# A change to a kernel

A Trainium2 kernel in Tile. Each change is traced through the code before it is run; then its result is given, and at the end why.

## The inputs

From the reference program:

~~~python
D_MODEL = 1024
BATCH = 1
SEQ = 256
DEPTH = 2
GRID_W = 64
ROPE_THETA = 10000.0
EPS = 1e-6
Q_BLOCK = 128
MLA_HEADS = 8
MLA_Q_LORA = 256
MLA_KV_LORA = 128
MLA_NOPE = 64
MLA_ROPE = 32
MLA_V = 64
MLA_QK = MLA_NOPE + MLA_ROPE
GQA_HEADS = 8
GQA_KV_HEADS = 2
GQA_HEAD_DIM = 64
POOL_WINDOWS = (2, 4, 8, 16)
POOL_GROUPS = 4
POOL_GROUP = 128
POOL_WIDTH = POOL_GROUPS * POOL_GROUP
N_BRANCH = 3
MLA_OUT = MLA_HEADS * MLA_V
GQA_OUT = GQA_HEADS * GQA_HEAD_DIM
D_FF = 2816
CONV_W = 3
IN_SIZES = (MLA_Q_LORA, MLA_KV_LORA, MLA_ROPE,
            GQA_HEADS * GQA_HEAD_DIM, GQA_KV_HEADS * GQA_HEAD_DIM, GQA_KV_HEADS * GQA_HEAD_DIM,
            POOL_WIDTH, N_BRANCH * D_MODEL)
IN_WIDTH = (MLA_Q_LORA + MLA_KV_LORA + MLA_ROPE
            + (GQA_HEADS + 2 * GQA_KV_HEADS) * GQA_HEAD_DIM
            + POOL_WIDTH + N_BRANCH * D_MODEL)
PLE_DIM = 256
HEAD_DIM = 64
DIFF_HEADS = 4
DSA_HEADS = 8
IDX_HEADS = 8
IDX_DIM = 64
TOPK_MAX = 256
N_GROUPS = 4
D_EXPERT = 256
def setup_inputs(seed=0):
    out = dict(first_inputs(seed))
    for name, value in second_inputs(seed + 1).items():
        if name != "x":
            out[name + "_2"] = value
    return out
def setup_inputs(seed=0):
    import zlib
    import numpy as np
    out = dict(_drawn_inputs(seed))
    spreads = {}
    factors = {'mla_q_norm_g': 2.944,
     'mla_q_head_g': 2.921,
     'mla_k_head_g': 2.713,
     'gqa_q_head_g': 3.018,
     'gqa_k_head_g': 2.96,
     'ffn_conv_b': 2.801,
     'diff_subln_g_2': 8.0,
     'ln1_g_2': 2.866,
     'ln1_b_2': 2.937,
     'b_route_group_2': 8.0,
     'b_route_expert_2': 8.0,
     'ln2_g_2': 3.539,
     'ln2_b_2': 3.038}
    for name, (base, spread) in spreads.items():
        noise = np.random.default_rng([zlib.crc32(name.encode()), seed]).standard_normal(out[name].shape)
        drawn = base * np.exp(spread * noise) if base else spread * noise
        out[name] = __import__('jax').numpy.asarray(drawn.astype(out[name].dtype))
    for name, factor in factors.items():
        out[name] = (out[name] * factor).astype(out[name].dtype)
    return out
~~~

## The kernel

This version passes the check below. Parts that the changes do not touch are left out, as marked.

~~~python
import math
from contextlib import ExitStack, nullcontext
import numpy as np
import concourse.bass as bass
import concourse.tile as tile
from concourse import mybir
F32 = mybir.dt.float32
F32R = mybir.dt.float32r
I32 = mybir.dt.int32
AF = mybir.ActivationFunctionType
ALU = mybir.AluOpType
AX = mybir.AxisListType
PSUM = bass.MemoryType.PSUM
P = 128
S = 256
# ... lines 16 to 22 left out
CAP = 32
# ... lines 24 to 27 left out
T_AN, T_FN, T_PS, T_CW, T_CB, T_QN, T_KVN, T_SUB, T_LG, T_LB = 0, 8, 16, 20, 152, 196, 198, 199, 200, 208
# ... lines 29 to 43 left out
class Merge:
# ... lines 45 to 47 left out
    def gate(self, b, cb):
        def f():
            net = self.net
            g = self.g[b, cb] = net.big([P, 4, S], name="gate")
# ... lines 52 to 55 left out
    def add(self, b, cb):
        def f():
# ... lines 58 to 60 left out
            first, last = b == self.order[0], b == self.order[-1]
            if first:
                self.m[cb] = net.big([P, 4, S], name="m")
            if last and self.parts is None:
                self.parts = net.new_h()
            def done(j, ps):
                g = self.g[b, cb][:, 2 * j:2 * j + 2]
                m = self.m[cb][:, 2 * j:2 * j + 2]
                if first:
                    nc.vector.scalar_tensor_tensor(m, g, 1.0, ps, op0=ALU.add, op1=ALU.mult)
                    return
                u = net.t2([P, 2, S])
                nc.vector.scalar_tensor_tensor(u, g, 1.0, ps, op0=ALU.add, op1=ALU.mult)
                nc.gpsimd.tensor_add(m, m, u)
                if last:
# ... lines 76 to 80 left out
class Net:
    def __init__(self, ctx, tc, ins, out, ring=6, hl=4, nb4=13, dbg=None):
        self.tc, self.nc, self.i, self.out, self.dbg = tc, tc.nc, ins, out, dbg or {}
        pool = lambda name, bufs, **k: ctx.enter_context(tc.tile_pool(name=name, bufs=bufs, **k))
        self.cp = pool("cp", 1)
        self.ring = pool("ring", ring)
        self.hl = pool("hl", hl)
        self.b4 = pool("b4", nb4)
# ... lines 89 to 91 left out
        self.acc = pool("acc", 4, space=PSUM)
# ... lines 93 to 99 left out
    def nm(self, s):
        self.n += 1
        return f"{s}_{self.n}"
    def big(self, shape, dt=F32, name="b"):
        return self.b4.tile(shape, dt, tag="b4", name=self.nm(name))
    def tmp(self, tag, shape, dt=F32, bufs=None):
        return self.tp.tile(shape, dt, tag=tag, name=self.nm(tag), **({"bufs": bufs} if bufs else {}))
# ... lines 107 to 112 left out
    def pacc(self):
        return self.acc.tile([P, 512], F32, tag="acc", name=self.nm("acc"))
    def pw(self):
        return self.w.tile([P, 512], F32, tag="w", name=self.nm("w"))
    def load_raw(self, src, shape):
        t = self.ring.tile([P, 2048], F32, tag="ring", name=self.nm("ring"))
# ... lines 119 to 131 left out
        at = (l * cols + c0) * rows + k0 * P * n
# ... lines 133 to 140 left out
    def unit(self, src):
# ... lines 142 to 145 left out
        step = -(-a // -(-a * per // 1024))
        for k in range(0, a, step):
            m = min(step, a - k)
# ... lines 149 to 153 left out
    def mm3(self, out, a, b, start, stop):
        mm = self.nc.tensor.matmul
        mm(out, a[0], b[0], start=start, stop=False)
        mm(out, a[0], b[1], start=False, stop=False)
        mm(out, a[1], b[0], start=False, stop=stop)
# ... lines 159 to 162 left out
    def proj_tok(self, xs, w, nk, c0, n, done):
        acc = [self.pacc() for _ in range(2)]
        step = min(4, nk)
        for k0 in range(0, nk, step):
            u = self.unit((w, k0, step, c0, n))
            for t in range(2):
                for k in range(step):
                    self.mm3(acc[t][:, :n], xs(k0 + k, t), u[k], k0 + k == 0, k0 + k == nk - 1)
        self.flush()
        for t in range(2):
            done(t, acc[t])
    def proj_feat(self, x, w, nk, c0, done):
        n = 2048 // nk
        for c in range(0, 512, n):
            u = self.unit((w, 0, nk, c0 + c, n))
            for j in range(n // 256):
                ps = self.pacc()
# ... lines 180 to 182 left out
    def feat_pair(self, ps, x, u, c, cut=1):
        n = S // cut
        for t in range(cut):
            for f in range(2):
                for k in range(len(u)):
                    wt = [part[:, c + f * P:c + (f + 1) * P] for part in u[k]]
                    self.mm3(ps[:, f * S + t * n:f * S + (t + 1) * n], wt, [v[:, t * n:(t + 1) * n] for v in x(k)],
                             k == 0, k == len(u) - 1)
    def proj_full(self, xs, srcs, nu, done):
        acc = [[self.pacc() for _ in range(2)] for _ in range(2)]
        for i in range(nu - 2):
            self.full_step(acc, xs, srcs, [i], nu)
        self.full_step(acc, xs, srcs, [nu - 2, nu - 1], nu)
        for t in range(2):
            for c in range(2):
                done(t, c, acc[t][c])
    def full_step(self, acc, xs, srcs, steps, nu):
        us = [self.unit(srcs(i)) for i in steps]
        for t in range(2):
            for i, u in zip(steps, us):
                for c in range(2):
                    for k in range(2):
                        wt = [part[:, c * 512:(c + 1) * 512] for part in u[k]]
                        self.mm3(acc[t][c], xs(2 * i + k, t), wt, i == 0 and k == 0, i == nu - 1 and k == 1)
    def to_parts(self, hh, ll, ps, scale=None):
        nc = self.nc
        if scale is None:
# ... lines 210 to 222 left out
    def transpose_x(self, src, gcol=None):
        nc = self.nc
        hh, ll = self.new_h()
        for t in range(2):
            sl = slice(t * P, (t + 1) * P)
            for j in range(2):
                ps = self.pw().rearrange("p (a b) -> p a b", a=4)
# ... lines 230 to 232 left out
                if gcol is None:
# ... lines 234 to 238 left out
    def rms_transpose(self, gcol):
        nc = self.nc
        xn = []
        for t in range(2):
# ... lines 243 to 247 left out
            with self.tc.issue_after(self.last_pow) if t else nullcontext():
                nc.gpsimd.tensor_scalar(rs, ss[:, 0:1], ss[:, 1:2], D * EPS, op0=ALU.add, op1=ALU.add)
            self.last_pow = nc.gpsimd.tensor_tensor(rs, rs, self.half[:, :1], op=ALU.pow).ins
            v = self.big([P, D], name="xn")
# ... lines 252 to 278 left out
    def softmax_T(self, lq, rk, scale, mask=None):
        nc = self.nc
        ps = self.pw()
        nk = [P, S] if mask is not None else [S, S]
# ... lines 283 to 289 left out
        if mask is None:
# ... lines 291 to 293 left out
        else:
            src = self.t2([P, 512])
            for t in range(2):
                sl = slice(off[t], off[t] + nk[t])
                nc.vector.tensor_tensor_reduce(src[:, sl], ps[:, sl], mask[:, sl], 1.0, -3e38, ALU.add, ALU.max,
                                               mx[:, t:t + 1])
            nc.vector.tensor_scalar(nm, mx, -scale, None, op0=ALU.mult)
        for t in range(2):
            sl = slice(off[t], off[t] + nk[t])
            sc = scale if mask is not None else scale[:, t:t + 1]
# ... lines 304 to 312 left out
    def probs_T(self, pr, causal):
        nc = self.nc
        ps = self.pw()
# ... lines 316 to 328 left out
    def rsqrt(self, dst, src, eps):
        nc = self.nc
        nc.gpsimd.tensor_scalar(dst, src, eps, None, op0=ALU.add)
# ... lines 332 to 338 left out
    def pair_out(self, pts, vs, causal, hh, ll):
        nc = self.nc
        ps = self.pw()
# ... lines 342 to 350 left out
    def weave(*gens):
        seqs = [list(g) for g in gens]
        order = sorted(((i + 0.5) / len(s), n, i) for n, s in enumerate(seqs) for i in range(len(s)))
        for _, n, i in order:
            seqs[n][i]()
    def first_layer(self, l):
# ... lines 357 to 371 left out
        with self.tc.issue_after(self.last_pow):
# ... lines 373 to 380 left out
        def rope(dst, src, tab, t, nh, half, bt, add):
# ... lines 382 to 386 left out
            add(dst, dst, bt)
# ... lines 388 to 390 left out
        pq, pkv = self.pw(), self.pw()
# ... lines 392 to 410 left out
        cH = self.big([P, 3, S], F32R, "cH")
        cL = self.big([P, 3, S], F32R, "cL")
# ... lines 413 to 418 left out
        gqT = self.big([P, 4, S], name="gqT")
# ... lines 420 to 426 left out
        def gqa_q(t, ps):
# ... lines 428 to 438 left out
            def f():
                tr = self.pw()
# ... lines 441 to 444 left out
        def gqa_kv(t, ps):
# ... lines 446 to 455 left out
            def f():
                tr = self.pw()
# ... lines 458 to 464 left out
        qT = [self.big([96, 4, S], name="qT") for _ in range(2)]
        kT = [self.big([96, 4, S], name="kT") for _ in range(2)]
        vm = self.big([P, 2, 8, 64], name="vm")
        def head_T(dst, src, t):
            def f():
                tr = self.pw()
# ... lines 471 to 484 left out
        def kv_half(t, hf, ps):
# ... lines 486 to 490 left out
            nc.vector.tensor_scalar(s4, s4, ss[:, t, 2:3], 96 * EPS, op0=ALU.add, op1=ALU.add)
# ... lines 492 to 497 left out
        def up(w, nk, k0, n, fn):
            u = self.unit((w, 0, nk, 0, 2 * n))
            acc = {}
            for t in range(2):
                for hf in range(2):
                    ps = acc[t, hf] = self.pacc()
# ... lines 504 to 507 left out
            for (t, hf), ps in acc.items():
# ... lines 509 to 511 left out
        pa = self.big([P, 4, 272], name="pa")
# ... lines 513 to 518 left out
        def pool_branch():
            po.extend(self.big([P, 4, S], F32R, "po") for _ in range(2))
            pb = self.big([P, 4, 272], name="pb")
            pc = self.big([P, 3, 272], name="pc")
            add = nc.gpsimd.tensor_add
            add(pb[:, :, 1:272], pa[:, :, 0:271], pa[:, :, 1:272])
            add(pc[:, :, 2:271], pb[:, 1:, 1:270], pb[:, 1:, 3:272])
            add(pb[:, 2:, 4:269], pc[:, 1:, 2:267], pc[:, 1:, 6:271])
            add(pc[:, 2:, 8:265], pb[:, 3:, 4:261], pb[:, 3:, 12:269])
# ... lines 528 to 534 left out
            for j in range(2):
                ps = self.pw()
# ... lines 537 to 565 left out
        def alloc(parts, name):
            return lambda: parts.extend(self.big([P, 4, S], F32R, name) for _ in range(2))
# ... lines 568 to 573 left out
        self.weave([alloc(og, "og")] + [gqa_head(h) for h in range(8)],
                   [mg.gate(2, 1), pool_branch, mg.gate(1, 0), mg.add(2, 0), mg.add(2, 1)])
        self.weave([alloc(om, "om")] + [mla_head(h) for h in range(8)],
                   [mg.gate(1, 1), mg.add(1, 0), mg.add(1, 1), mg.gate(0, 0), mg.gate(0, 1)])
        mg.add(0, 0)()
        mg.add(0, 1)()
# ... lines 580 to 584 left out
    def residual(self, mh, ml, w, alpha):
        nc = self.nc
        def done(t, cb, ps):
            xv = self.x[:, t, cb * 512:(cb + 1) * 512]
            if alpha is None:
                nc.vector.tensor_add(xv, xv, ps)
            else:
                nc.vector.scalar_tensor_tensor(xv, xv, alpha, ps, op0=ALU.mult, op1=ALU.add)
        self.proj_full(lambda k, t: (mh[:, k, t * P:(t + 1) * P], ml[:, k, t * P:(t + 1) * P]),
                       lambda u: (w, 2 * u, 2, 0, D), 4, done)
    def ffn(self, l):
# ... lines 596 to 601 left out
        acc = [[self.pacc() for _ in range(2)] for _ in range(2)]
        parts = {}
        def up(j):
            ps = []
            for g in range(2):
                u = self.unit((w_up, 0, 8, g * DFF + j * 256, 256))
                ps.append(self.pw())
                self.feat_pair(ps[g], lambda k: (hh[:, k], ll[:, k]), u, 0)
            cv = [self.t2([P, 2, S]) for _ in range(2)]
            for g in range(2):
# ... lines 612 to 616 left out
                for f in range(2):
                    o, u = cv[g][:, f], ps[g][:, f * S:(f + 1) * S]
                    nc.vector.scalar_tensor_tensor(o[:, 1:], u[:, :S - 1], tap(0, f), o[:, 1:], op0=ALU.mult, op1=ALU.add)
                    nc.vector.scalar_tensor_tensor(o[:, :S - 1], u[:, 1:], tap(2, f), o[:, :S - 1], op0=ALU.mult,
                                                   op1=ALU.add)
            nc.scalar.activation(cv[0], cv[0], AF.Silu)
            nc.gpsimd.tensor_mul(cv[0], cv[0], cv[1])
            a = self.big([P, 2, 2, S], F32R, "a")
            nc.scalar.copy(a[:, 0], cv[0])
            self.mark = nc.vector.tensor_sub(a[:, 1], cv[0], a[:, 0].bitcast(F32)).ins
            parts[j] = a
        def down(*js):
# ... lines 629 to 631 left out
            self.full_step(acc, xs, lambda j: (w_dn, 2 * j, 2, 0, D), js, nb)
        for j in range(nb):
            up(j)
            if 0 < j < nb - 1:
                down(j - 1)
        down(nb - 2, nb - 1)
        for t in range(2):
            for cb in range(2):
                xv = self.x[:, t, cb * 512:(cb + 1) * 512]
                nc.vector.tensor_add(xv, xv, acc[t][cb])
# ... lines 642 to 648 left out
    def rotations(self):
# ... lines 650 to 653 left out
        with self.tc.issue_after(self.mark):
# ... lines 655 to 659 left out
        nc.vector.tensor_scalar(k, a, 1 / (2 * math.pi), magic, op0=ALU.mult, op1=ALU.add)
        nc.vector.tensor_scalar(k, k, -magic, None, op0=ALU.add)
        c1 = 6.28125
        c2 = float(np.float32(2 * math.pi - c1).view(np.int32) & ~0xFFF)
        c2 = float(np.array(int(c2), np.int32).view(np.float32))
        c3 = 2 * math.pi - c1 - c2
        for cc in (c1, c2, c3):
            nc.vector.scalar_tensor_tensor(a, k, -cc, a, op0=ALU.mult, op1=ALU.add)
# ... lines 668 to 670 left out
        nc.vector.tensor_scalar(b, b, -1.0, math.pi / 2, op0=ALU.mult, op1=ALU.add)
# ... lines 672 to 677 left out
        with self.tc.issue_after(self.last_pow):
# ... lines 679 to 681 left out
    def second_layer(self, l, out=None):
# ... lines 683 to 700 left out
        nc.gpsimd.tensor_scalar(nlam, nlam, -lam_init, None, op0=ALU.add)
# ... lines 702 to 709 left out
        iq = [self.big([P, 10, 64], name="iq") for _ in range(2)]
        iw = self.tmp("iw", [P, 2, 8], bufs=1)
        iqT = self.big([P, 4, S], name="iqT")
# ... lines 713 to 715 left out
        def idx_b(t, ps):
# ... lines 717 to 719 left out
            def f():
                tr, tk = self.pw(), self.pw()
# ... lines 722 to 731 left out
        def idx_scores(t):
            def f():
                n = P * (t + 1)
                sc = score[:, sls[t]]
                for j in range(4):
                    b, hs = 64 * (j % 2), (2 * (j // 2), 2 * (j // 2) + 1)
                    ps = self.pw()[:, :2 * n]
# ... lines 739 to 743 left out
                    for m, h in enumerate(hs):
                        nc.vector.scalar_tensor_tensor(sc, r[:, m * n:(m + 1) * n],
                                                       iw[:, t, 2 * h + j % 2:2 * h + j % 2 + 1],
                                                       cm[:, sls[t]] if j + m == 0 else sc, op0=ALU.mult, op1=ALU.add)
# ... lines 748 to 760 left out
        def heads_T(name, c0):
            dst = self.big([P, 4, S], name=name)
            def done(t, ps):
# ... lines 764 to 766 left out
                def f():
                    tr = self.pw()
# ... lines 769 to 774 left out
        def values(name, c0):
            dst = self.big([P, 2, 512], name=name)
# ... lines 777 to 787 left out
        def alloc(parts, name):
            return lambda: parts.extend(self.big([P, 4, S], F32R, name) for _ in range(2))
        def diff_head(h):
            def f():
# ... lines 792 to 800 left out
                for t in range(2):
                    nc.vector.scalar_tensor_tensor(pr[0][:, sls[t]], pr[1][:, sls[t]], r[:, t:t + 1], pr[0][:, sls[t]],
                                                   op0=ALU.mult, op1=ALU.add)
                pt = self.probs_T(pr[0], True)
                ps = self.pw()
                vv = lambda k: T["dv"][:, k, h * P:(h + 1) * P]
                nc.tensor.matmul(ps[:, :P], pt[:, :P], vv(0), start=True, stop=True)
                nc.tensor.matmul(ps[:, P:S], pt[:, P:S], vv(0), start=True, stop=False)
                nc.tensor.matmul(ps[:, P:S], pt[:, S:S + P], vv(1), start=False, stop=True)
                ss = self.tmp("dss", [P, 2], bufs=2)
                rs = self.tmp("drs", [P, 2], bufs=2)
                o = self.t2([P, S])
                for t in range(2):
                    nc.scalar.activation(o[:, t * P:(t + 1) * P], ps[:, t * P:(t + 1) * P], AF.Square,
                                         accum_out=ss[:, t:t + 1])
                nc.vector.scalar_tensor_tensor(rs, su[0], 128 * LN_EPS, su[0], op0=ALU.mult, op1=ALU.mult)
                nc.vector.tensor_add(ss, ss, rs)
                nc.gpsimd.tensor_tensor(rs, ss, self.half[:, :2], op=ALU.pow)
                for t in range(2):
                    nc.vector.tensor_scalar(o[:, t * P:(t + 1) * P], ps[:, t * P:(t + 1) * P], rs[:, t:t + 1], None,
                                            op0=ALU.mult)
                tr = self.pw()
                for t in range(2):
                    nc.tensor.transpose(tr[:, t * P:(t + 1) * P], o[:, t * P:(t + 1) * P], self.ident)
                self.to_parts(ya[0][:, h], ya[1][:, h], tr[:, :S], self.gsub[:, l])
            return f
        def dsa_head(h):
            def f():
                b, j = 64 * (h % 2), h // 2
                pr, su = self.softmax_T(lambda t: T["sq"][b:b + 64, j, t * P:(t + 1) * P],
                                        lambda n: T["sk"][b:b + 64, j, :n], 0.125, mb)
                self.normalise(pr, su, True)
                self.pts[h % 2] = self.probs_T(pr, True)
                if h % 2:
                    self.pair_out(self.pts, [lambda k, n=n: T["sv"][:, k, 64 * n:64 * n + 64] for n in (h - 1, h)],
                                  True, yb[0][:, j], yb[1][:, j])
            return f
        mg = Merge(self, xf, w_in, 3656, [(("w_branch_diff_2", l), ya), (("w_branch_dsa_2", l), yb)], (0, 1))
        self.weave([alloc(ya, "ya")] + [diff_head(h) for h in range(4)] + [topk(1)],
                   [late(heads_T, "sq", 1536), late(heads_T, "sk", 2048), late(values, "sv", 2560), mg.gate(0, 0)])
        self.weave([alloc(yb, "yb")] + [dsa_head(h) for h in range(8)],
                   [mg.gate(0, 1), mg.add(0, 0), mg.add(0, 1), mg.gate(1, 0), mg.gate(1, 1)])
        mg.add(1, 0)()
        mg.add(1, 1)()
        w_out = ("w_out_2", l)
        self.load_ahead([(w_out, k, 2, 0, D) for k in range(0, 8, 2)])
        self.early, self.slot = [], 0
        self.early = [self.weights(src) for src in [self.gate_embed(l)[:, 2 * n * D:2 * (n + 1) * D] for n in range(2)]
                      + [self.expert("gate", l, 0)]]
        self.residual(*mg.parts, w_out, ALPHA)
        self.dump("sr", l, self.x)
        nxt = [(("w_in_2", l + 1), k0, 4, c0, n) for c0, n in ((3072, 320), (3392, 264), (0, 512)) for k0 in (0, 4)][:5]
        self.experts(l, rows, lambda: self.load_ahead(nxt) if l + 1 < DEPTH else None)
        self.layer_norm(l, out)
    def norm_rows(self):
        r = self.ln_rows = self.cp.tile([8 * DEPTH, 512], F32, name="ln_rows")
# ... lines 857 to 864 stand in the diff
        return ps
    def moments(self, t):
        nc = self.nc
        st = self.tmp("st", [P, 2, 6], bufs=2)
        mv = self.tmp("mv", [P, 2], bufs=2)
        rs = self.tmp("lrs", [P, 1], bufs=2)
        for n in range(2):
            nc.vector.bn_stats(st[:, n], self.x[:, t, n * 512:(n + 1) * 512])
        nc.vector.bn_aggr(mv, st.rearrange("p a b -> p (a b)"))
        self.rsqrt(rs, mv[:, 1:2], LN_EPS)
# ... lines 875 to 881 stand in the diff
                sl = slice(h * 512, (h + 1) * 512)
                x = self.x[:, t, sl]
                nc.vector.scalar_tensor_tensor(x, x, mu, gb[h], op0=ALU.subtract, op1=ALU.mult)
                nc.vector.scalar_tensor_tensor(x, x, rs, gb[2 + h], op0=ALU.mult, op1=ALU.add)
                if out is not None:
                    nc.sync.dma_start(out[0, t * P:(t + 1) * P, sl], x)
    def experts(self, l, rows, ahead):
        nc, i = self.nc, self.i
        c = self.c
        v3 = lambda ap, a: ap.rearrange("p (a b) -> p a b", a=a)
        ft = self.ft[:, l]
        gain = lambda k: (ft[:, T_LG + k:T_LG + k + 1], ft[:, T_LB + k:T_LB + k + 1])
        wr = self.t2([P, 8, 64])
        nc.sync.dma_start(wr, i["wr"][l].rearrange("(p c) f -> p c f", p=P))
        z = [self.big([P, 8, P], name="z") for _ in range(2)]
        xr = [self.big([P, 4, S], name="xr") for _ in range(2)]
        lg, pick, m8, wk = (self.small([P, 2, 64])[:, :, :40] for _ in range(4))
        nc.gpsimd.memset(lg[:, :, 32:40], NEG)
        nc.gpsimd.memset(pick, 3e38)
        le = lg[:, :, :32].rearrange("p t (g e) -> p t g e", g=4)
        row = lambda a, t, g: a[:, t, 8 * g:8 * g + 8]
        e8, el, sel, w2 = (self.tmp(n, [P, 2, 8], bufs=1) for n in ("re8", "rel", "rsel", "rw2"))
        oh = self.tmp("roh", [P, 2, 4], bufs=1)
        sm, den = (self.tmp(n, [P, 2], bufs=1) for n in ("rsm", "rden"))
        pr4 = self.small([P, 2, 4, 8])
        nmx = self.tmp("rnm", [P, 2, 2], bufs=1)
        mask, place, cnt, comb = (self.small([P, 2, 32]) for _ in range(4))
        oneh = [self.big([P, 32, CAP], name="oneh") for _ in range(2)]
        for t in range(2):
            mu, rs = self.moments(t)
            xv = self.x[:, t].rearrange("q (p c) -> q c p", c=8)
            for n in range(2):
                nc.vector.tensor_scalar(z[t][:, 4 * n:4 * n + 4], xv[:, 4 * n:4 * n + 4], mu, rs, op0=ALU.subtract,
                                        op1=ALU.mult)
        turned, logits = [None, None], []
        for t in range(2):
            sl = slice(t * P, (t + 1) * P)
            for j in range(2):
                ps = self.pw()
                for a in range(4):
                    turned[t] = nc.tensor.transpose(ps[:, a * P:(a + 1) * P], z[t][:, 4 * j + a], self.ident).ins
                for a in range(4):
                    self.affine(j, xr[j][:, a, sl], ps[:, a * P:(a + 1) * P], *gain(4 * j + a))
        for t in range(2):
            sl = slice(t * P, (t + 1) * P)
            ps = self.pw()
            for k in range(8):
                nc.tensor.matmul(ps[:, :64], xr[k // 4][:, k % 4, sl], wr[:, k], start=k == 0, stop=k == 7)
            logits.append(ps)
        masked = None
        for t in range(2):
            with self.tc.issue_after(masked) if t else nullcontext():
                nc.vector.tensor_add(lg[:, t, :36], logits[t][:, :36], rows[:, R_BR:R_BR + 36])
            for g in (4, 0, 1, 2, 3):
                nc.vector.max(row(m8, t, g), row(lg, t, g))
            nc.vector.tensor_copy(pick[:, t, 32:33], m8[:, t, 32:33])
            nc.vector.tensor_copy(v3(pick[:, t, :32], 4)[:, :, :2], v3(m8[:, t, :32], 4)[:, :, :2])
            for g in (4, 0, 1, 2, 3):
                nc.vector.match_replace(out=row(wk, t, g), in_to_replace=row(pick, t, g), in_values=row(lg, t, g),
                                        imm_value=-3e38)
                if g == 4:
                    nc.vector.tensor_scalar(oh[:, t], wk[:, t, 32:36], -2e38, None, op0=ALU.is_lt)
            masked = nc.vector.scalar_tensor_tensor(v3(mask[:, t], 4), v3(wk[:, t, :32], 4), -2e38,
                                                    oh[:, t, :, None].to_broadcast([P, 4, 8]), op0=ALU.is_lt,
                                                    op1=ALU.mult).ins
        for t in range(2):
            masked = nc.vector.tensor_scalar(place[:, t], mask[:, t], -1e4, 1e4, op0=ALU.mult, op1=ALU.add).ins
        for t in range(2):
            ps = self.pw()
            nc.tensor.matmul(ps[:, :32], c[:, C_TRI:C_TRI + P], mask[:, t], start=True, stop=True)
            self.counted = nc.tensor.matmul(ps[:, 32:64], self.ones, mask[:, t], start=True, stop=True).ins
            if t:
                nc.vector.tensor_add(place[:, 1], place[:, 1], cnt[:, 0])
            with self.tc.issue_after(masked):
                nc.vector.tensor_add(place[:, t], place[:, t], ps[:, :32])
            nc.vector.tensor_copy(cnt[:, t], ps[:, 32:64])
            placed = self.one_hot(oneh[t], place[:, t], 0, 4)
        with self.tc.issue_after(placed):
            for t in range(2):
                placed = self.one_hot(oneh[t], place[:, t], 4, 32)
        ohb = oh[:, :, :, None].to_broadcast([P, 2, 4, 8])
        nc.vector.tensor_mul(pr4, le, ohb)
        nc.vector.reduce_sum(el, pr4.rearrange("p t g e -> p t e g"), axis=AX.X)
        nc.vector.reduce_sum(sel, mask.rearrange("p t (g e) -> p t e g", g=4), axis=AX.X)
        nc.vector.reduce_max(nmx[:, 1], el, axis=AX.X)
        nc.gpsimd.tensor_scalar(nmx[:, 0], m8[:, :, 32], -1.0, None, op0=ALU.mult)
        nc.gpsimd.tensor_scalar(nmx[:, 1], nmx[:, 1], -1.0, None, op0=ALU.mult)
        for t in range(2):
            nc.scalar.activation(e8[:, t, :4], lg[:, t, 32:36], AF.Exp, bias=nmx[:, 0, t:t + 1], accum_out=sm[:, t:t + 1])
            nc.scalar.activation(e8[:, t], el[:, t], AF.Exp, bias=nmx[:, 1, t:t + 1])
        nc.gpsimd.tensor_mul(w2, sel, e8)
        nc.vector.reduce_sum(den, w2, axis=AX.X)
        nc.vector.tensor_mul(den, den, sm)
        nc.vector.reciprocal(den, den)
        nc.gpsimd.tensor_mul(w2, w2, den[:, :, None].to_broadcast([P, 2, 8]))
        for t in range(2):
            nc.gpsimd.tensor_mul(v3(comb[:, t], 4), oh[:, t, :, None].to_broadcast([P, 4, 8]),
                                 w2[:, t, None, :].to_broadcast([P, 4, 8]))
        nc.gpsimd.tensor_add(cnt[:, 0], cnt[:, 0], cnt[:, 1])
        mx = self.tmp("emx", [P, 1], bufs=1)
        nc.vector.reduce_max(mx, cnt[:, 0], axis=AX.X)
        over = self.tmp("over", [P, 7], bufs=1)
        nc.vector.tensor_scalar(over, c[:, C_THR:C_THR + 7], mx, None, op0=ALU.is_lt)
        nc.vector.reduce_sum(mx, over, axis=AX.X)
        more = self.tmp("more", [P, 1], I32, bufs=1)
        nc.vector.tensor_copy(more, mx)
        def keep(after):
            for h in range(2):
                with self.tc.issue_after(after):
                    g1, b1 = (self.spread(l, 0, r, h) for r in range(2))
                for t in range(2):
                    x = self.x[:, t, h * 512:(h + 1) * 512]
# ... lines 994 to 1000 stand in the diff
            with self.tc.For_i(0, n, 1):
                nc.vector.tensor_scalar(place, place, -float(CAP), None, op0=ALU.add)
                again = [self.big([P, 32, CAP], name="oneh") for _ in range(2)]
                for t in range(2):
                    self.one_hot(again[t], place[:, t])
                self.expert_pass(l, z, again, comb, gain, self.spare)
    def affine(self, j, dst, src, scale, offset):
        if j % 2 == 0:
            self.nc.scalar.activation(dst, src, AF.Identity, scale=scale, bias=offset)
        else:
            self.last_affine = self.nc.vector.tensor_scalar(dst, src, scale, offset, op0=ALU.mult, op1=ALU.add).ins
    def one_hot(self, out, place, a=0, b=32):
        n = b - a
        return self.nc.vector.tensor_tensor(out[:, a:b], self.c[:, None, C_IOTA:C_IOTA + CAP].to_broadcast([P, n, CAP]),
                                            place[:, a:b, None].to_broadcast([P, n, CAP]), op=ALU.is_equal).ins
    def weights(self, src, bare=False):
        if self.early:
            return self.early.pop(0)
        n = self.slot if self.slot < 3 else (self.slot - 3) % (self.n_ring + self.n_hl + 2) + 3
        self.slot += 1
        if n < 2:
            parts = [self.big([P, D], name="we") for _ in range(2)]
        elif n == 2:
            parts = [self.t2([P, 512]) for _ in range(4)]
        elif n < 3 + self.n_ring:
            parts = [self.ring.tile([P, 2 * D], F32, tag="ring", name=self.nm("we"))]
        elif n < 3 + self.n_ring + self.n_hl:
            parts = [self.hl.tile([P, 2 * D], F32, tag="HL", name=self.nm("we"))]
        else:
            parts = [self.xp.tile([P, 2 * D], F32, tag=("hH", "hL")[n - 3 - self.n_ring - self.n_hl], name=self.nm("we"))]
        if bare:
            return parts[0], [parts[0][:, q:q + 512] for q in range(0, 2 * D, 512)]
        return self.quarters(parts, src)
    def spare(self, src, bare=False):
        return self.quarters([self.hl.tile([P, 2 * D], F32, tag="HL", name=self.nm("we"))], src)
    def quarters(self, parts, src):
        out, n = [], 2 * D // len(parts)
        for j, t in enumerate(parts):
            self.nc.sync.dma_start(t, src[:, j * n:(j + 1) * n])
            out += [t[:, q:q + 512] for q in range(0, n, 512)]
        return out
    def expert(self, w, l, e):
# ... lines 1043 to 1053 stand in the diff
                ps = self.pw()
                ks = range(per * j, per * j + per)
                for a, k in enumerate(ks):
                    for t in range(2):
                        mm(ps[:, a * n:(a + 1) * n], z[t][:, k], flat(oneh[t])[:, pair * S + lo:pair * S + lo + n],
                           start=t == 0, stop=t == 1)
                for a, k in enumerate(ks):
# ... lines 1061 to 1079 stand in the diff
                xg = pair_tiles()
                gather(xg, g // 2 + 1, 0, S)
            sil = self.t2([P, S])
            hid = self.t2([P, 2, P])
# ... lines 1084 to 1090 stand in the diff
                nc.tensor.transpose(tr[:, j * P:(j + 1) * P], hid[:, j], self.ident)
            for t in range(2):
                nc.tensor.transpose(tr[:, S + t * P:S + (t + 1) * P], flat(oneh[t])[:, g * P:(g + 1) * P], self.ident)
            hs = self.t2([P, 512])
            self.evac(hs, tr)
            ps = self.pw()
            for t in range(2):
                mm(ps[:, :4], flat(oneh[t])[:, g * P:(g + 1) * P], comb[:, t, 4 * g:4 * g + 4], start=t == 0, stop=t == 1)
            own = self.tmp("own", [P, 4], bufs=2)
# ... lines 1100 to 1108 stand in the diff
                        nc.sync.dma_start(v.rearrange("p (c f) -> p c f", c=2)[:, :, n * 512:(n + 1) * 512],
                                          src[:, :, n * 512:(n + 1) * 512])
                wd = [q for _, q in wd]
            y = self.big([P, D], name="y")
            def down(n):
                pd = self.pw()
                sl = slice(n * 512, (n + 1) * 512)
                for j in range(2):
                    for e in range(4):
                        mm(pd[32 * e:32 * e + 32], hs[:, j * P + 32 * e:j * P + 32 * e + 32], wd[e][2 * j + n],
                           start=j == 0, stop=j == 1, tile_position=(0, 32 * e))
                if n == 0:
                    nc.scalar.activation(y[:, sl], pd, AF.Identity, scale=sw)
                else:
                    nc.vector.tensor_scalar(y[:, sl], pd, sw, None, op0=ALU.mult)
            def scatter(t, n):
                sl = slice(n * 512, (n + 1) * 512)
                pb = self.pw()
# ... lines 1127 to 1133 stand in the diff
                for t in range(2):
                    scatter(t, 1)
            else:
                down(1)
# ... lines 1138 to 1155 stand in the diff
            x0(0, 0)
            x0(0, 1, (0,))
        with self.tc.issue_after(self.counted):
            x0(0, 1, (1,))
        after = yield
        for t, ks in ((0, (2, 3)), (1, range(4))):
            with self.tc.issue_after(after):
                for k in ks:
                    x0(t, k)
            after = yield
        for n in range(2, 4):
            w = self.weights(src[:, 2 * n * D:2 * (n + 1) * D])
            for k in range(2 * n, 2 * n + 2):
                for t in range(2):
                    step(t, k, xr[1][:, k % 4], w, k % 2, 7)
            yield
        pT = self.t2([P, 2, S])
        nc.sync.dma_start(pT, i["pT"][l].rearrange("(p c) t -> p c t", p=P))
        tg = [self.big([P, D], name="tg") for _ in range(2)]
        sl = lambda h: slice(h * 512, (h + 1) * 512)
        for t in range(2):
            for h in range(2):
# ... lines 1178 to 1193 stand in the diff
    f = np.float32
    c = np.zeros((P, C_N), f)
    p = np.arange(P)
    c[:, C_ID:C_ID + P] = np.eye(P)
    tri = np.where(p[None, :] <= p[:, None], 0.0, NEG).astype(f)
    c[:, C_CM:C_CM + P] = tri
    c[:, C_CM + 2 * P:C_CM + 3 * P] = tri
    c[:, C_TRI:C_TRI + P] = p[:, None] < p[None, :]
    c[:, C_IOTA:C_IOTA + 32] = np.arange(32)
    c[:, C_OWN:C_OWN + 4] = p[:, None] // CAP == np.arange(4)
    c[:, C_THR:C_THR + 7] = CAP * np.arange(1, 8)
    t = np.arange(S)
    for cc, cs, rot in ((C_CCM, C_SSM, 32), (C_CCG, C_SSG, 64)):
        n = rot // 4
        inv = (f(10000.0) ** (-np.arange(n, dtype=f) / f(n))).astype(f)
        ang = np.concatenate([(t // 64).astype(f)[:, None] * inv, (t % 64).astype(f)[:, None] * inv], -1)
        co, si = np.cos(ang).astype(f), np.sin(ang).astype(f)
        lay = lambda a: a.reshape(2, P, rot).transpose(1, 0, 2).reshape(P, 2 * rot)
        c[:, cc:cc + 2 * rot] = lay(np.concatenate([co, co], -1))
        c[:, cs:cs + 2 * rot] = lay(np.concatenate([-si, si], -1))
    inv = (f(1.0) / f(500000.0) ** (np.arange(0, 16, 2, dtype=f) / f(16))).astype(f)
    c[:, C_INVF:C_INVF + 16] = np.concatenate([inv, inv])
    for g, w in enumerate((2, 4, 8, 16)):
        n = np.clip(t + w - w // 2, 0, S) - np.clip(t - w // 2, 0, S)
        e = (f(w) / n.astype(f)).astype(f)
        c[:, C_EDGE + 16 * g:C_EDGE + 16 * g + 16] = np.concatenate([e[:8], e[-8:]])[None]
    return c
def _blocks(name, w):
    rows, cols = WIDE[name]
    assert w.shape == (DEPTH, rows, cols) and sum(b[1] for b in BLOCKS[name]) == cols
    out = []
    for l in range(DEPTH):
        for c0, n, nk in BLOCKS[name]:
            out.append(w[l, :, c0:c0 + n].reshape(-1, nk, P, n).transpose(0, 2, 1, 3).reshape(-1))
    return np.concatenate(out)
def _arrays(inputs):
    g = {n: np.asarray(v) for n, v in inputs.items()}
    a = {n: g[n] for n in _WEIGHTS + _LN}
    a |= {n: _blocks(n, g[n]) for n in WIDE}
    L = DEPTH
    cols = lambda v: v.reshape(L, -1, P).transpose(0, 2, 1)
    a["ft"] = np.concatenate(
        [cols(g["attn_norm_g"]), cols(g["ffn_norm_g"]), cols(g["pool_scale"]),
         cols(g["ffn_conv_w"].reshape(L, -1)), cols(g["ffn_conv_b"]), cols(g["mla_q_norm_g"]),
         cols(g["mla_kv_norm_g"]), cols(g["diff_subln_g_2"]),
         g["ln1_g_2"].reshape(L, P, 8), g["ln1_b_2"].reshape(L, P, 8)], -1)
    swap = lambda v: np.concatenate([v[:, v.shape[1] // 2:], v[:, :v.shape[1] // 2]], -1)
    qh, kh, gq, gk = g["mla_q_head_g"], g["mla_k_head_g"], g["gqa_q_head_g"], g["gqa_k_head_g"]
    a["rows"] = np.concatenate(
        [qh, swap(qh[:, 64:]), kh, swap(kh[:, 64:]), gq, swap(gq), gk, swap(gk),
         g["diff_lambda_2"].reshape(L, 256), g["b_route_expert_2"], g["b_route_group_2"]], -1)
    a["wr"] = np.concatenate([g["w_route_expert_2"], g["w_route_group_2"],
                              np.zeros((L, D, 28), g["w_route_group_2"].dtype)], -1)
    a["pT"] = g["p_2"][:, 0].transpose(0, 2, 1)
    a["pos"] = g["positions_2"][0].reshape(2, P).T
    a["const"] = _constants()
    return {n: np.ascontiguousarray(v) for n, v in a.items()}
def program(tc, ins, out, dbg=None):
    with ExitStack() as ctx:
        net = Net(ctx, tc, ins, out, dbg=dbg)
# ... lines 1254 to 1260 left out
def kernel(**inputs):
# ... lines 1262 to 1265 left out
    ins = {n: nc.dram_tensor(f"in_{n}", a.shape, mybir.dt.from_np(a.dtype), kind="ExternalInput").ap()
           for n, a in arrays.items()}
    out = nc.dram_tensor("out_x", (1, S, D), F32, kind="ExternalOutput").ap()
    with tile.TileContext(nc) as tc:
        program(tc, ins, out)
    r = run_bass_kernel_spmd(nc, [{f"in_{n}": a for n, a in arrays.items()}], core_ids=[0])
    return r.results[0]["out_x"]
~~~

## The check

Each version is built for the chip and then run in the instruction-level simulator with its race detector on. The run must end, and the outputs must be finite and agree with the reference within bounds. A version can fail by a data race, a semaphore race, a deadlock, NaN or inf, wrong values, a read of memory that it has not written, or a refusal by the build. The simulator fills memory that was never written with NaN and refuses most reads of bytes that still belong to an earlier tile. Tile gives a tile its slot at its first write; tiles of one tag take their slots in the order in which the code first writes them, while other ready work may be reordered; a deadlock over slots is found when the kernel is built.

## Change 1, to the kernel above

~~~diff
--- before.py
+++ after.py
@@ -857,8 +857,8 @@
         for j, n in enumerate(("ln1_g", "ln1_b", "ln2_g", "ln2_b")):
             n_rows = 2 * DEPTH
             self.nc.sync.dma_start(r[j * n_rows:(j + 1) * n_rows], self.i[f"{n}_2"].rearrange("l (a n) -> (l a) n", a=2))
-    def spread(self, l, norm, which, h):
-        ps = self.pw()
+    def spread(self, l, norm, which, h, ps=None):
+        ps = self.pw() if ps is None else ps
         r = (2 * norm + which) * 2 * DEPTH + 2 * l + h
         n = 8 * DEPTH
         self.nc.tensor.matmul(ps, self.ident[:n, r:r + 1].to_broadcast([n, P]), self.ln_rows, start=True, stop=True)
@@ -875,7 +875,7 @@
         return mv[:, 0:1], rs
     def layer_norm(self, l, out=None):
         nc = self.nc
-        gb = [self.spread(l, 1, r // 2, r % 2) for r in range(4)]
+        gb = self.gb
         for t in range(2):
             mu, rs = self.moments(t)
             for h in range(2):
@@ -994,7 +994,7 @@
                     zv = z[t].rearrange("q c p -> q p c")[:, 64 * h:64 * h + 64]
                     nc.vector.scalar_tensor_tensor(v3(x, 64), zv, ALPHA, v3(g1, 64), op0=ALU.mult, op1=ALU.mult)
                     nc.vector.scalar_tensor_tensor(x, b1, ALPHA, x, op0=ALU.mult, op1=ALU.add)
-        self.expert_pass(l, z, oneh, comb, gain, self.weights, keep, self.embed(l, xr, turned[0]))
+        self.expert_pass(l, z, oneh, comb, gain, self.weights, (keep, self.embed(l, xr, turned[0])))
         ahead()
         n = nc.values_load(more[0:1, 0:1], min_val=0, max_val=7)
         with self.tc.If(n > 0):
@@ -1043,11 +1043,12 @@
         return self.i[f"w_exp_{w}_2"][l, e // 8, e % 8].rearrange("(p c) f -> p (c f)", p=P)
     def gate_embed(self, l):
         return self.i["w_ple_gate_2"][l].rearrange("(p c) f -> p (c f)", p=P)
-    def expert_pass(self, l, z, oneh, comb, gain, weights, keep=None, embed=None):
+    def expert_pass(self, l, z, oneh, comb, gain, weights, main=None):
         nc = self.nc
         mm = nc.tensor.matmul
         flat = lambda ap: ap.rearrange("p a b -> p (a b)")
         pair_tiles = lambda: [self.big([P, 4, S], name="xg") for _ in range(2)]
+        keep, embed = main or (None, None)
         def gather(xg, pair, lo, n):
             per = 512 // n
             for j in range(8 // per):
@@ -1061,19 +1062,29 @@
                     self.affine(j, xg[k // 4][:, k % 4, lo:lo + n], ps[:, a * n:(a + 1) * n], *gain(k))
         xg = pair_tiles()
         gather(xg, 0, 0, P)
-        if embed is not None:
+        if main:
             next(embed)
         for g in range(8):
+            final = main and g == 7
             ps = self.pw()
             h0 = (g % 2) * P
+            last = None
             for m, w in enumerate(("gate", "up")):
+                if final and m:
+                    next(embed)
                 wt = [weights(self.expert(w, l, 4 * g + e)) for e in range(4)]
                 for k in range(8):
                     for e in range(4):
-                        last = mm(ps[32 * e:32 * e + 32, m * S:(m + 1) * S],
-                                  xg[k // 4][:, k % 4, h0 + 32 * e:h0 + 32 * e + 32],
-                                  wt[e][k // 2][:, k % 2 * S:(k % 2 + 1) * S], start=k == 0, stop=k == 7,
-                                  tile_position=(0, 32 * e)).ins
+                        if final and m and k == 0 and e == 3:
+                            last = embed.send(last)
+                        with self.tc.issue_after(last) if final and m and k == 0 and e == 3 else nullcontext():
+                            last = mm(ps[32 * e:32 * e + 32, m * S:(m + 1) * S],
+                                      xg[k // 4][:, k % 4, h0 + 32 * e:h0 + 32 * e + 32],
+                                      wt[e][k // 2][:, k % 2 * S:(k % 2 + 1) * S], start=k == 0, stop=k == 7,
+                                      tile_position=(0, 32 * e)).ins
+            if final:
+                with self.tc.issue_after(last):
+                    self.gb = [self.spread(l, 1, r // 2, r % 2, self.pacc()) for r in range(4)]
             if g == 0:
                 gather(xg, 0, P, P)
             elif g % 2 and g < 7:
@@ -1084,7 +1095,7 @@
             nc.scalar.activation(sil, ps[:, :S], AF.Silu)
             nc.vector.tensor_mul(hid, sil.rearrange("s (p c) -> s c p", c=2),
                                  ps[:, S:].rearrange("s (p c) -> s c p", c=2))
-            if g == 0 and keep is not None:
+            if main and g == 0:
                 keep(last)
             tr = self.pw()
             for j in range(2):
@@ -1100,9 +1111,8 @@
             sw = self.tmp("sw", [P, 1], bufs=2)
             nc.vector.tensor_mul(own, ps[:, :4], self.c[:, C_OWN:C_OWN + 4])
             nc.vector.reduce_sum(sw, own, axis=AX.X)
-            halves = keep is not None and g == 7
-            wd = [weights(self.expert("down", l, 4 * g + e), halves) for e in range(4)]
-            if halves:
+            wd = [weights(self.expert("down", l, 4 * g + e), final) for e in range(4)]
+            if final:
                 for n in range(2):
                     for e, (v, _) in enumerate(wd):
                         src = self.expert("down", l, 4 * g + e).rearrange("p (c f) -> p c f", c=2)
@@ -1127,7 +1137,7 @@
                 mm(pb, hs[:, S + t * P:S + (t + 1) * P], y[:, sl], start=True, stop=True)
                 nc.vector.tensor_add(self.x[:, t, sl], self.x[:, t, sl], pb)
             down(0)
-            if halves:
+            if final:
                 for t in range(2):
                     scatter(t, 0)
                 down(1)
@@ -1138,18 +1148,16 @@
                 for t in range(2):
                     for n in range(2):
                         scatter(t, n)
-            if embed is not None:
-                try:
-                    embed.send(last)
-                except StopIteration:
-                    embed = None
+            if main and g < 5:
+                embed.send(last)
     def embed(self, l, xr, turned):
         nc, i = self.nc, self.i
         src = self.gate_embed(l)
         acc = {(t, h): self.pacc() for t in range(2) for h in range(2)}
         def step(t, n, lhs, w, a, last, hs=(0, 1)):
             for h in hs:
-                nc.tensor.matmul(acc[t, h], lhs[:, t * P:(t + 1) * P], w[2 * a + h], start=n == 0, stop=n == last)
+                m = nc.tensor.matmul(acc[t, h], lhs[:, t * P:(t + 1) * P], w[2 * a + h], start=n == 0, stop=n == last)
+            return m.ins
         w = [self.weights(src[:, 2 * n * D:2 * (n + 1) * D]) for n in range(2)]
         x0 = lambda t, k, hs=(0, 1): step(t, k, xr[0][:, k], w[k // 2], k % 2, 7, hs)
         with self.tc.issue_after(turned):
@@ -1178,16 +1186,20 @@
                 v = tg[t][:, sl(h)]
                 nc.scalar.activation(v, acc[t, h], AF.Tanh, scale=0.5)
                 nc.gpsimd.tensor_scalar(v, v, 0.5, 0.5, op0=ALU.mult, op1=ALU.add)
+        yield
         w = self.weights(i["w_ple_2"][l].rearrange("(p c) f -> p (c f)", p=P))
+        after = yield
         acc = {(t, h): self.pacc() for t in range(2) for h in range(2)}
-        for k in range(2):
-            for t in range(2):
-                step(t, k, pT[:, k], w, k, 1)
+        with self.tc.issue_after(after):
+            for k in range(2):
+                for t in range(2):
+                    last = step(t, k, pT[:, k], w, k, 1)
         for t in range(2):
             for h in range(2):
                 v, x = tg[t][:, sl(h)], self.x[:, t, sl(h)]
                 nc.vector.tensor_mul(v, v, acc[t, h])
                 nc.gpsimd.tensor_add(x, x, v)
+        yield last
 _WEIGHTS = ["x", "pool_w", "w_exp_gate_2", "w_exp_up_2", "w_exp_down_2", "w_ple_2", "w_ple_gate_2"]
 _LN = ["ln1_g_2", "ln1_b_2", "ln2_g_2", "ln2_b_2"]
 def _constants():
~~~

### Trace

1. The hunks, in order.
- `spread` gains `ps=None`, so a caller can pass its own PSUM tile.
- `layer_norm` reads `self.gb` instead of four `pw()` spreads (tag "w").
- `experts` passes `(keep, embed)` as `main`; the `For_i` call passes none.
- `expert_pass` unpacks `main`.
- The group loop gains `final`, a `next(embed)` before the "up" weights of g=7, an `embed.send(last)` at m=1, k=0, e=3, and four spreads into `pacc()` tiles (tag "acc", 4 slots).
- The `keep` test and `halves` are renamed to `main` and `final`.
- The end-of-group send runs only for g<5.
- `step` returns its last matmul.
- The tail of `embed` gains three yields; the `w_ple_2` load and the second `acc` set move into g=7.

2. Does the generator have as many yields as resumptions? The printed yields are Y1 after the first `x0` calls, Y2 and Y3 in the `(t, ks)` loop, Y4 and Y5 in `for n in range(2, 4)`, Y6 after Tanh, Y7 after the `w_ple_2` load, and Y8 `yield last`.
- The first `next` reaches Y1.
- The sends after g=0, 1, 2, 3, 4 reach Y2, Y3, Y4, Y5, Y6.
- g=5 and g=6 send nothing.
- `next(embed)` at g=7, m=1 reaches Y7, and the send at e=3 reaches Y8 and returns an instruction.

That gives eight resumptions for eight yields, and no StopIteration. The value sent at Y7 is the e=2 matmul, so it is not None.

3. Does the interruption break the accumulation in `ps`? At m=1, k=0, e=0..2 write quadrants 0..2 of one "w" bank with `start=True`. The embed matmuls then go to `acc` tiles in other banks, and e=3 starts quadrant 3. The Trainium skill, "PSUM — Partial Sum Buffer", states that a first matmul clears the written bits only in the bank that holds its output, on the quadrants it writes. The `acc` starts therefore leave the bits of `ps` alone. Each `acc[t, h]` runs k=0 with start and k=1 with stop over a whole bank.

4. Do the manual edges form a cycle? The eight embed matmuls follow the e=2 matmul, the e=3 matmul follows the last embed matmul, and the four spreads follow the k=7, e=3 matmul. Every edge points to an earlier traced instruction. The embed matmuls need four "acc" slots, which the first set released at the Tanh reads after g=4. The spreads need four more, released by `tensor_mul(v, v, acc[t, h])`, which needs only `tg` and the embed matmuls. This chain has no loop.

5. Which slot does each weight load take? `self.slot` is 3 after the three early loads, which serve the two embed weights and gate e=0 of g=0.
- g=0 takes 11 slots, 3..13; g=1 takes 14..25; g=2 takes 26..37, and the n=2 embed weight takes 38.
- g=3 takes 39..50, the n=3 weight 51, and g=4 takes 52..63.
- g=5 takes 64..75, g=6 takes 76..87, and the gate of g=7 takes 88..91.
- `w_ple_2` takes 92, up takes 93..96, and down takes 97..100.

The total of 98 calls is the same as before; the place of `w_ple_2` moved from 64 to 92. The setting of `n_ring` and `n_hl` is left out. With 6 and 4, the period is 12 and every load from 15 on takes the tag of the load 12 earlier. Slot 92 follows 80 (up of g=6), 96 follows 84 (down of g=6), and 97..100 follow 85..88. All those readers precede the new writes in trace order. For 97..100, n = (97−3)%12+3 = 13, then 14, 3 and 4, so each is a single [P, 2·D] tile, and the `bare` return of `parts[0]` is whole.

6. Do `tg` and `pT` starve their pools by living until g=7? The first `acc` set is now released at the same point as before, and `tg` holds two "b4" slots from g=4 to g=7. At an odd group, the live "b4" tiles are `z` (2), `oneh` (2), old and new `xg` (4), `tg` (2) and `y` (1 or 2), which is at most 12 of 13. `xr` and the early embed weights are released by their last matmuls at Y5. `pT` holds one `t2` slot, beside `sil`, `hid` and `hs`. The `t2` buffer count is left out. Before the change, four `t2` tiles for gate e=0 plus `wr` were live together, so four live tiles fit.

7. Are the values of `x` unchanged? `tensor_add(x, x, v)` on GpSimd moves from after g=4 to the middle of g=7. It stays after `keep`, which overwrites `x` at g=0, and everything else on `x` is an addition. GpSimd touches only SBUF operands there. The index `spread(l, 1, r // 2, r % 2)` is the same as before: for l=0, r=0..3 gives rows 8, 9, 12 and 13 of `ln_rows`, which has 16 rows. `gb[h]` is the gain and `gb[2 + h]` is the bias. Only rounding order shifts.

8. Who writes `self.gb` before `layer_norm` reads it? `final` is true once per main pass, at g=7, so each layer sets it before its own `layer_norm(l, out)`. In the `For_i` pass `main` is None, `final` is None, `nullcontext()` is chosen, and `self.gb` is not rebound. The call `weights(..., final)` passes None as `bare`, which `spare` accepts.

9. Do the `gb` tiles survive until `layer_norm`? They hold all four "acc" slots through the rest of g=7, `ahead()`, and the `If`/`For_i` block. Any `pacc()` in that span would wait on a release that comes only after the block. The printed code in that span uses `self.pw()` in `down`, `scatter`, `gather` and the `own` matmul, and `pacc` appears only under `final` and inside `embed`. The body of `load_ahead` is left out; its callers pass weight descriptions. SBUF tiles such as `z` and `comb` already cross that block, but a PSUM tile crossing it is new, and the Trainium skill does not say how the builder treats that. The next `pacc()` comes in the following layer, after the eight `scalar_tensor_tensor` reads of `gb` release the slots.

10. Are the `layer_norm` reads legal and free of collisions? Each `scalar_tensor_tensor` takes one PSUM input, `gb[h]` or `gb[2 + h]`, as it did with "w" tiles. The four `gb` tiles are live together and sit in four banks of their own. TensorE writes each once, and VectorE reads them much later behind a tracked dependency. Removing the spreads from `layer_norm` drops four "w" allocations and no wait that another instruction relied on.

11. Weighing. The yield count matches, the accumulation groups keep their own banks, the weight rotation reuses only released slots, and the arithmetic is unchanged. The riskiest new access is the read of `gb` after holding all four "acc" banks across the conditional block. It is closed by `final = main and g == 7`, which keeps the inner pass from asking for an "acc" slot. The residual risk is a slot deadlock in `t2` or "b4", whose counts close on the printed lines only with a small margin. The version should pass.

Verdict before the run: it passes the check (chance of passing: 77 in 100).

### Result

The version passed the check.

## Why change 1 passed

A near version deadlocked:

~~~text
DeadlockException: Deadlock detected!
Tile oneh_1848_12323 (needed by I-12309, BassTileConditionalBlock from kernel.py::999) is waiting for a slot of tag 'b4' of pool 'b4' (bufs=13); only 8 of that tag's slots are held (by oneh_1603_10955, oneh_1604_10956, tg_1785_11973, tg_1786_11974, xg_1796_12064, xg_1797_12065, z_1582_10932, z_1583_10933), but this control-flow block can't start until as many are free as its body uses.
Tile we_2117_13721 (needed by I-13725, InstDMACopy from kernel.py::1120) is waiting for a slot of tag 'ring' of pool 'ring' (bufs=6); all of that tag's slots are held by we_1820_12153, we_2091_13592, we_2092_13594, we_2093_13596, we_2094_13598, we_2116_13720.
[cut]
~~~

From that version to this one (the hunks that bear on the fault; 2 others are left out):

~~~diff
--- before.py
+++ after.py
@@ -995,15 +995,14 @@
                     nc.vector.scalar_tensor_tensor(v3(x, 64), zv, ALPHA, v3(g1, 64), op0=ALU.mult, op1=ALU.mult)
                     nc.vector.scalar_tensor_tensor(x, b1, ALPHA, x, op0=ALU.mult, op1=ALU.add)
-        def overflow():
-            n = nc.values_load(more[0:1, 0:1], min_val=0, max_val=7)
-            with self.tc.If(n > 0):
-                with self.tc.For_i(0, n, 1):
-                    nc.vector.tensor_scalar(place, place, -float(CAP), None, op0=ALU.add)
-                    again = [self.big([P, 32, CAP], name="oneh") for _ in range(2)]
-                    for t in range(2):
-                        self.one_hot(again[t], place[:, t])
-                    self.expert_pass(l, z, again, comb, gain, self.spare)
-        self.expert_pass(l, z, oneh, comb, gain, self.weights, (keep, self.embed(l, xr, turned[0]), overflow))
+        self.expert_pass(l, z, oneh, comb, gain, self.weights, (keep, self.embed(l, xr, turned[0])))
         ahead()
+        n = nc.values_load(more[0:1, 0:1], min_val=0, max_val=7)
+        with self.tc.If(n > 0):
+            with self.tc.For_i(0, n, 1):
+                nc.vector.tensor_scalar(place, place, -float(CAP), None, op0=ALU.add)
+                again = [self.big([P, 32, CAP], name="oneh") for _ in range(2)]
+                for t in range(2):
+                    self.one_hot(again[t], place[:, t])
+                self.expert_pass(l, z, again, comb, gain, self.spare)
     def affine(self, j, dst, src, scale, offset):
         if j % 2 == 0:
@@ -1068,10 +1067,10 @@
         for g in range(8):
             final = main and g == 7
-            if final:
-                overflow()
             ps = self.pw()
             h0 = (g % 2) * P
             last = None
             for m, w in enumerate(("gate", "up")):
+                if final and m:
+                    next(embed)
                 wt = [weights(self.expert(w, l, 4 * g + e)) for e in range(4)]
                 for k in range(8):
~~~

The near version failed in the "b4" pool (`nb4=13`) at the overflow block, which it entered in g=7 with `tg` still live. The rule comes from the message: a control-flow block "can't start until as many are free as its body uses".

The near version called `overflow()` under `if final:` at the start of g=7. Eight "b4" slots were then held, two each of `oneh`, `tg`, `xg` and `z`, leaving five. The remaining readers of `oneh`, `tg` and `xg` are traced after the block, `z` is read by the block's own body, and the message shows that none of them had been released. The message therefore puts the body's use above five. In the printed lines the body writes two `again` tiles, a pair of `xg` for each of four pairs and a `y` for each group; how the builder counts them is not shown. The "ring" wait in the message is likely a consequence; the message is cut there.

Here `with self.tc.If(n > 0):` stands after the main `self.expert_pass(...)` and `ahead()`. The readers of `oneh`, `tg` and `xg` all precede it, and of those eight tiles only `z` is still held at the block, because the body reads it. The four `gb` tiles cross it too, but `final = main and g == 7` keeps the body from calling `pacc()`. The pass settles the build and the simulator, not the chip.

The trace in hindsight. No step that the verdict rests on is false, but step 6 misplaces two releases: `xr[0]` and the early embed weights have their last matmuls in the `(t, ks)` loop, before Y3, not at Y5. Its bound for g=4 to g=7 is unchanged. Step 9 came nearest to deciding the case: it checked "acc" across the `If`/`For_i` block. No step counted free "b4" slots at that block's entry, where the near version deadlocked; step 6 counted only the main pass, with 12 of 13 correct as a bound. Step 5 rested on assumed values 6 and 4 for `n_ring` and `n_hl`; the message confirms only `bufs=6` for "ring". Step 6 rested on the left-out `t2` count, step 9 on the left-out `load_ahead`. The pass settles those slot doubts and shows that the builder accepts PSUM tiles held across the block.

To carry over. When a change lengthens tile lifetimes near a `tc.If` or `For_i` block, count per tag the slots held at the block's entry by tiles whose remaining readers are all after the block, since the body may need them.
